# A change to a kernel

A Trainium2 kernel in raw Bass. Each change is traced through the code before it is run; then its result is given, and at the end why.

## The inputs

From the reference program:

~~~python
D_MODEL = 1024
BATCH = 1
SEQ = 1024
DEPTH = 1
N_HEADS = 8
HEAD_DIM = 64
ATTN_WIDTH = N_HEADS * HEAD_DIM
CONV_CH = D_MODEL - ATTN_WIDTH
IN_COLS = 2 * CONV_CH + 3 * ATTN_WIDTH
CONV_WIDTH = 31
ROT_DIM = HEAD_DIM // 4
ROPE_THETA = 500000.0
DILATED_PATTERNS = ((128, 1), (512, 4), (2048, 16))
N_EXPERTS = 32
TOP_K = 4
D_FF = D_MODEL
SWIGLU_LIMIT = 7.0
SWIGLU_ALPHA = 1.702
MOE_BLOCK = 128
NORM_EPS = 1e-6
kernel_name = "hybrid_conv_dilated_attn_moe_adaln"
F32 = jnp.float32
_drawn_inputs = setup_inputs
def setup_inputs(seed: int = 0) -> dict:
    key = jax.random.key(seed)
    ks = jax.random.split(key, 24)
    def nrm(k, shape, scale):
        return jax.random.normal(k, shape, F32) * scale
    x = nrm(ks[0], (BATCH, SEQ, D_MODEL), 1.0)
    c = nrm(ks[1], (BATCH, D_MODEL), 1.0)
    positions = (jax.random.randint(ks[2], (BATCH, 1), 0, 4096, dtype=jnp.int32)
                 + jnp.arange(SEQ, dtype=jnp.int32)[None, :])
    return {
        "x": x,
        "c": c,
        "positions": positions,
        "w_ada": nrm(ks[3], (DEPTH, D_MODEL, 6 * D_MODEL), 0.5 * D_MODEL ** -0.5),
        "b_ada": nrm(ks[4], (DEPTH, 6 * D_MODEL), 0.02),
        "g_mix": 1.0 + nrm(ks[5], (DEPTH, D_MODEL), 0.05),
        "w_in": nrm(ks[6], (DEPTH, D_MODEL, IN_COLS), D_MODEL ** -0.5),
        "conv_w": nrm(ks[7], (DEPTH, CONV_WIDTH, 1, CONV_CH), CONV_WIDTH ** -0.5),
        "conv_b": nrm(ks[8], (DEPTH, CONV_CH), 0.02),
        "conv_ln_g": 1.0 + nrm(ks[9], (DEPTH, CONV_CH), 0.05),
        "conv_ln_b": nrm(ks[10], (DEPTH, CONV_CH), 0.02),
        "w_out": nrm(ks[11], (DEPTH, D_MODEL, D_MODEL), D_MODEL ** -0.5),
        "g_ffn": 1.0 + nrm(ks[12], (DEPTH, D_MODEL), 0.05),
        "w_router": nrm(ks[13], (DEPTH, D_MODEL, N_EXPERTS), D_MODEL ** -0.5),
        "b_router": nrm(ks[14], (DEPTH, N_EXPERTS), 0.01),
        "w_gu": nrm(ks[15], (DEPTH, N_EXPERTS, D_MODEL, 2 * D_FF), D_MODEL ** -0.5),
        "b_gu": nrm(ks[16], (DEPTH, N_EXPERTS, 2 * D_FF), 0.02),
        "w_down": nrm(ks[17], (DEPTH, N_EXPERTS, D_FF, D_MODEL), D_FF ** -0.5),
        "b_down": nrm(ks[18], (DEPTH, N_EXPERTS, D_MODEL), 0.02),
        "g_final": 1.0 + nrm(ks[19], (D_MODEL,), 0.05),
    }
def setup_inputs(seed=0):
    import zlib
    import numpy as np
    out = dict(_drawn_inputs(seed))
    spreads = {}
    factors = {'g_mix': 3.934,
     'conv_b': 6.215,
     'conv_ln_g': 4.508,
     'conv_ln_b': 21.65,
     'b_router': 13.891,
     'b_gu': 8.0,
     'b_down': 24.442,
     'g_ffn': 2.859}
    for name, (base, spread) in spreads.items():
        noise = np.random.default_rng([zlib.crc32(name.encode()), seed]).standard_normal(out[name].shape)
        drawn = base * np.exp(spread * noise) if base else spread * noise
        out[name] = __import__('jax').numpy.asarray(drawn.astype(out[name].dtype))
    for name, factor in factors.items():
        out[name] = (out[name] * factor).astype(out[name].dtype)
    return out
~~~

## The kernel

This version passes the check below. Parts that the changes do not touch are left out, as marked.

~~~python
import math
from contextlib import ExitStack
import numpy as np
import concourse.bass as bass
from concourse import mybir
F32 = mybir.dt.float32
BF16 = mybir.dt.bfloat16
I32 = mybir.dt.int32
U32 = mybir.dt.uint32
ALU = mybir.AluOpType
ACT = mybir.ActivationFunctionType
AX_X = mybir.AxisListType.X
P = 128
T = 1024
TT = T // P
D = 1024
KD = D // P
HALF = 512
CH = 512
CT = CH // P
TAPS = 31
PADDED = T + TAPS - 1
HEADS = 8
HD = 64
ROT = 16
THETA = 500000.0
QT = HEADS * HD // P
NE = 32
TOPK = 4
LIMIT = 7.0
ALPHA = 1.702
EPS = 1e-6
PIECE = 256
SLOTS = 256
WIDTHS = tuple(range(64, SLOTS + 1, 32))
CLASSES = len(WIDTHS)
MORE = 16
VISITS = NE + MORE
NEVER = 8192.0
RING = 12
RING1 = 8
BIG = 1e30
FT = D // P
LINKS_PER_VISIT = 7
ROUND = 12582912.0
TWO_PI_A = 6.28125
TWO_PI_B = float(np.float32(round((2 * math.pi - 6.28125) * 2**20) / 2**20))
TWO_PI_C = float(2 * math.pi - TWO_PI_A - TWO_PI_B)
class Chain:
    def __init__(self, engine, sem):
        self.engine, self.sem, self.count, self.base = engine, sem, 0, 0
    def loop(self, turn, per):
        self.start, self.per = self.count, per
        self.base = turn * per
    def end(self, times):
        assert self.count - self.start == self.per, (self.count - self.start, self.per)
        self.base = (times - 1) * self.per
    def mark(self, ins):
        self.count += 1
        ins.then_inc(self.sem, 1)
    def wait(self):
        self.engine.wait_ge(self.sem, self.base + self.count)
    def __call__(self, ins):
        self.mark(ins)
        self.wait()
def decoder_layer(nc, x, c, positions, w_ada, b_ada, g_mix, w_in, conv_w, conv_b, conv_ln_g, conv_ln_b,
                  w_out, g_ffn, w_router, b_router, w_gu, b_gu, w_down, b_down, g_final, out):
    ctx = ExitStack()
    with ctx:
        def sb(name, shape, dt=F32):
            return ctx.enter_context(nc.sbuf_tensor(name, shape, dt))
        def sem(name):
            return ctx.enter_context(nc.semaphore(name))
        xn_rows = nc.dram_tensor("xn_rows", (T, D), F32).ap()
        sum_rows = nc.dram_tensor("sum_rows", (T + SLOTS, D), F32).ap()
        ring = sb("ring", [P, RING, KD, PIECE])
        high = ring[:, RING1:RING].rearrange("p s k n -> p (s k n)")
        qT = high[:, 0:QT * T].rearrange("p (f t) -> p f t", f=QT)
        kT = high[:, QT * T:2 * QT * T].rearrange("p (f t) -> p f t", f=QT)
        at_h = 0
        at_u = at_h + KD * T
        at_y = at_u + CT * PADDED
        at_v = at_y + CT * T
        at_trig = at_v + TT * HALF
        at_mask = at_trig + 2 * T
        arena = sb("arena", [P, at_mask + T])
        def part(start, size, **dims):
            view = arena[:, start:start + size]
            if dims:
                (name, n), = dims.items()
                view = view.rearrange(f"p ({name} n) -> p {name} n", **{name: n})
            return view
# ... lines 93 to 113 left out
        h2T = [part(at_v + i * D, D, k=KD) for i in range(2)]
        acc_sb = [part(at_v + 2 * D + i * D, D) for i in range(2)]
        square = part(at_trig, D)
        b_down_sb = arena[0:NE, at_trig + D:at_trig + 2 * D]
        gate2_b = part(at_u + 2 * D, D)
        g_cols = part(at_u + 3 * D, TT * NE * 4).bitcast(BF16).rearrange("p (t e n) -> p t e n", t=TT, e=NE)
        gates = part(at_mask, TT * NE, t=TT)
        place = part(at_mask + TT * NE, TT * NE, t=TT)
        g_rest = part(at_mask + 2 * TT * NE, TT * NE, t=TT)
        is_before = part(at_y, MORE * NE, o=MORE)
        more_before = part(at_y + MORE * NE, MORE * NE, o=MORE)
        xT = part(at_v, KD * SLOTS, k=KD)
        got = [part(at_v + 2 * D + b * D, D) for b in range(2)]
        actT = part(at_y, FT * SLOTS, k=FT)
        yT = part(at_y + FT * SLOTS, KD * SLOTS, k=KD)
        y_nat = [part(at_h + b * D, D) for b in range(2)]
        onehot = part(at_h + 2 * D, TT * SLOTS // 2).bitcast(BF16).rearrange("p (t n) -> p t n", t=TT)
        g_buf, u_buf, s_buf, t_buf = (part(at_h + 3 * D + i * 2 * SLOTS, 2 * SLOTS, k=2) for i in range(4))
        fin = part(at_u, 4 * D, t=4)
        fin_square = part(at_y, D)
        g_fin_b = part(at_v, D)
# ... lines 135 to 140 left out
        C_ADA, C_MIX, C_FFN, C_CB, C_LG, C_LB = 8, 56, 64, 72, 76, 80
        conv_cols = sb("conv_cols", [P, TAPS * CT])
        bgu = sb("bgu", [P, NE, 2 * FT])
# ... lines 144 to 182 left out
        bias_e = sb("bias_e", [P, 2 * FT])
# ... lines 184 to 186 left out
        look = sb("look", [P, 2, 2])
        here = sb("here", [P, 2, 2])
# ... lines 189 to 195 left out
        v_int = sb("v_int", [P, 2, VISITS + 1], I32)
        o_tmp = sb("o_tmp", [P, 4, MORE])
        n_vis = sb("n_vis", [P, 1], I32)
        bank = [ctx.enter_context(nc.psum_tensor(f"bank{i}", [P, HALF], F32)) for i in range(4)]
        wide = [ctx.enter_context(nc.psum_tensor(f"wide{i}", [P, 2 * HALF], F32)) for i in range(2)]
        def half(i):
            return bank[i][:, :] if i < 4 else wide[(i - 4) // 2][:, (i % 2) * HALF:(i % 2 + 1) * HALF]
        list_ps = half(7)[:, 0:16].rearrange("p (b n) -> p b n", b=2)
        names = """small_loaded consts_made idents_made iotas_made chain_pool chain_dve
# ... lines 205 to 209 left out
            gate2_loaded b_down_loaded mixed mix_read x1_made ssq2_made rstd2_made xn_made xn_turned h2_low h2_high
            logits_summed top_made exp4_made picked_made gatesT_made bd_summed bd_read acc_made
            placed counted settles tables_ready zeros_made
            list_made list_summed gather_ready gathered_a gathered_b x2_turned x2_made
            pair_summed g_made pair_read t_made s_made act_made y_summed y_copied y_turned y_made
            scattered_a scattered_b g_final_loaded fin_ssq fin_rstd fin_made""".split()
        S = {n: sem(n) for n in names}
        dense_loaded = [sem(f"dense_loaded{i}") for i in range(RING1)]
        x_loaded = [sem(f"x_loaded{t}") for t in range(TT)]
        x_back = [sem(f"x_back{b}") for b in range(2)]
        xn_stored = [sem(f"xn_stored{b}") for b in range(2)]
        acc_stored = [sem(f"acc_stored{b}") for b in range(2)]
        fin_loaded = [sem(f"fin_loaded{b}") for b in range(4)]
        fin_stored = [sem(f"fin_stored{b}") for b in range(4)]
        piece_loaded = [sem(f"piece_loaded{i}") for i in range(RING)]
        def columns(w, first):
            return w[:, first:first + PIECE].rearrange("(k p) n -> p k n", p=P)
        def rows(v, n=P):
            return v.rearrange("(q p) -> q p", p=n)
        dense = [(columns(w_ada, i * PIECE), "mod_summed", i + 1) for i in range(8)]
        AG = len(dense)
        dense += [(columns(w_in, first), "ag_summed", used)
                  for first, used in ((0, 7), (CH, 8), (PIECE, 15), (CH + PIECE, 16))]
        QK = len(dense)
# ... lines 234 to 237 left out
        dense += [(columns(w_ada, (20 + i) * PIECE), "gates_summed", 5 + i) for i in range(4)]
        OUT = len(dense)
        dense += [(columns(w_out, i * PIECE), "mixed", TT) for i in range(4)]
        def dense_piece(n):
            return ring[:, n % RING1]
        def ring_slot(i):
            return (i + 6) % RING
        block = ctx.enter_context(nc.Block())
        @block.sync
        def _(sp):
            for t in range(TT):
                sp.dma_start(x_in[:, t, :], x[t * P:(t + 1) * P, :]).then_inc(x_loaded[t], 16)
            for n, (src, _, _) in enumerate(dense):
                if n >= RING1:
                    sp.wait_ge(S[dense[n - RING1][1]], dense[n - RING1][2])
                sp.dma_start(dense_piece(n), src).then_inc(dense_loaded[n % RING1], 16)
            def expert_piece(e, i):
                w, first = (w_gu, (i // 2) * PIECE + (i % 2) * D) if i < 8 else (w_down, (i - 8) * PIECE)
                return w[bass.ds(e, 1), :, first:first + PIECE].rearrange("a (k p) n -> p (a k) n", p=P)
            for i in range(RING):
                slot = ring_slot(i)
                if slot < RING1:
                    last = max(n for n in range(len(dense)) if n % RING1 == slot)
                    sp.wait_ge(S[dense[last][1]], dense[last][2])
                else:
                    sp.wait_ge(S["scored"], TT * HEADS)
                sp.dma_start(ring[:, slot], expert_piece(0, i)).then_inc(piece_loaded[i], 16)
            sp.wait_ge(S["tables_ready"], 1)
            with sp.Fori(1, VISITS) as v:
                cls = sp.value_load(v_int[0:1, 1, bass.ds(v, 1)], min_val=0, max_val=CLASSES)
                with sp.If(cls > 0):
                    e = sp.value_load(v_int[0:1, 0, bass.ds(v, 1)], min_val=0, max_val=NE - 1)
                    for i in range(RING):
                        if i < 8:
                            sp.wait_ge(S["pair_summed"], v * FT + (2 * (i // 2 + 1) - FT))
                        else:
                            sp.wait_ge(S["y_summed"], v * KD + (2 * (i - 7) - KD))
                        sp.dma_start(ring[:, ring_slot(i)], expert_piece(e, i)).then_inc(piece_loaded[i], 16)
            for t in range(TT):
                sp.wait_ge(S["fin_made"], t + 1)
                sp.dma_start(out[t * P:(t + 1) * P, :], fin[:, t % 4, :]).then_inc(fin_stored[t % 4], 16)
            for b in range(4):
                sp.wait_ge(fin_stored[b], 16 * TT // 4)
        @block.gpsimd
        def _(pool):
            link = Chain(pool, S["chain_pool"])
            G = nc.gpsimd
            def diagonal(m, view, value, base, pattern):
                link(G.affine_select(out=view, in_=view, compare_op=ALU.not_equal, fill=value, base=base, pattern=pattern,
                                     channel_multiplier=1))
# ... lines 288 to 313 left out
            def rsqrt_mean(t, sums, mean, result, ready, done):
                pool.wait_ge(S[ready], t + 1)
                link(G.tensor_scalar(mean[:, t:t + 1], sums[:, t:t + 1], 1.0 / D, EPS, ALU.mult, ALU.add))
                G.tensor_tensor(result[:, t:t + 1], mean[:, t:t + 1], minus_half[:, :], ALU.pow).then_inc(S[done], 1)
            for t in range(TT):
                rsqrt_mean(t, ssq, mean_sq, rstd, "ssq_made", "rstd_made")
            def reload(t):
                pool.dma_start(x_again[:, t % 2, :], x[t * P:(t + 1) * P, :]).then_inc(x_back[t % 2], 16)
# ... lines 322 to 354 left out
            def settle(before=None):
                if before is not None:
                    pool.wait_ge(S["settles"], before)
                G.tensor_tensor(settled[:, :], minus_half[0:1, :], minus_half[0:1, :], ALU.add).then_inc(S["settles"], 1)
            def gather(n, before=None):
                pool.wait_ge(S["gather_ready"], n + 1)
                settle(before)
                for b, done in enumerate(("gathered_a", "gathered_b")):
                    pool.indirect_dma_start(got[b], None, xn_rows, bass.IndirectOffsetOnAxis(ap=gather_i[:, b:b + 1], axis=0),
                                            bounds_check=T - 1, oob_is_err=False).then_inc(S[done], 16)
            def scatter(n):
                for b, done in enumerate(("scattered_a", "scattered_b")):
                    pool.wait_ge(S["y_made"], n * 4 + (2 * b + 2))
                    settle(n * 3 + (b + 1))
                    pool.indirect_dma_start(sum_rows, bass.IndirectOffsetOnAxis(ap=scatter_i[:, b:b + 1], axis=0), y_nat[b], None,
                                            bounds_check=T + SLOTS - 1, oob_is_err=True, compute_op=ALU.add).then_inc(S[done], 16)
            gather(0)
            with pool.Fori(0, VISITS) as v:
                cls = pool.value_load(v_int[0:1, 1, bass.ds(v, 1)], min_val=0, max_val=CLASSES)
                with pool.If(cls > 0):
                    scatter(v)
                    gather(v + 1, v * 3 + 3)
            n = pool.value_load(n_vis[0:1, 0:1], min_val=NE, max_val=VISITS)
            scatter(n)
            pool.wait_ge(S["scattered_a"], n * 16 + 32)
            settle(n * 3 + 3)
            pool.wait_ge(S["scattered_b"], n * 16 + 32)
# ... lines 382 to 391 left out
        def _(act):
            A = nc.scalar
# ... lines 394 to 453 left out
            def copy_attn(qt):
                act.wait_ge(S["attn_turned"], qt + 1)
                A.copy(attnT[:, :, qt * P:(qt + 1) * P], half(3).rearrange("p (f t) -> p f t", f=QT)).then_inc(S["attn_made"], 1)
            ITEMS = TT * HEADS
# ... lines 458 to 484 left out
            def turn_x(n):
                for k in range(KD):
                    if k % 2 == 0:
                        act.wait_ge(S["x2_turned"], n * 4 + (k // 2 + 1))
                    ins = A.activation(xT[:, k, :], wide[0][:, (k % 4) * SLOTS:(k % 4 + 1) * SLOTS], ACT.Identity,
                                       scale=scale2[:, k:k + 1], bias=mod2[:, k:k + 1])
                    if k % 2:
                        ins.then_inc(S["x2_made"], 1)
            act.wait_ge(S["tables_ready"], 1)
            for m in range(2):
                A.copy(yT[:, m, 0:1], yT[:, m, 1:2]).then_inc(S["y_copied"], 1)
            turn_x(0)
            with act.Fori(0, VISITS) as v:
                cls = act.value_load(v_int[0:1, 1, bass.ds(v, 1)], min_val=0, max_val=CLASSES)
                with act.If(cls > 0):
                    for j in range(FT):
                        act.wait_ge(S["g_made"], v * FT + (j + 1))
                        A.activation(s_buf[:, j % 2, :], g_buf[:, j % 2, :], ACT.Sigmoid, scale=ALPHA).then_inc(S["s_made"], 1)
                    turn_x(v + 1)
                    for m in range(KD):
                        act.wait_ge(S["y_summed"], v * KD + (m + 1))
                        A.copy(yT[:, m, :], half(6 + m % 2)[:, 0:SLOTS]).then_inc(S["y_copied"], 1)
            for t in range(TT):
                act.wait_ge(fin_loaded[t % 4], 16 * (t // 4 + 1))
                if t >= 1:
# ... lines 510 to 512 left out
        def _(dve):
            link = Chain(dve, S["chain_dve"])
            V = nc.vector
# ... lines 516 to 640 left out
            ITEMS = TT * HEADS
# ... lines 642 to 759 left out
            link(V.tensor_copy(g_cols[:, :, :, 5], g_rest))
            for b in range(2):
                dve.wait_ge(acc_stored[b], 16 * TT // 2)
            for buf in (got[0], got[1], part(at_y, 4 * D)):
                V.memset(buf, 0.0)
            V.tensor_copy(here[:, 0, :], slot_id[:, :])
            link(V.memset(wide[1][:, :], 0.0))
            for ps in bank:
                V.memset(ps[:, :], 0.0).then_inc(S["pair_read"], 1)
            dve.wait_ge(S["pair_read"], 4)
            V.memset(o_tmp[:, 3, :], 0.0).then_inc(S["tables_ready"], 1)
            def write_list(n):
                e = dve.value_load(v_int[0:1, 0, bass.ds(n, 1)], min_val=0, max_val=NE - 1)
                V.tensor_copy(g_e[:, :, :], g_cols[:, :, bass.ds(e, 1), :].rearrange("p t a n -> p t (a n)"))
                link(V.tensor_scalar(place_e[:, :], place[:, :, bass.ds(e, 1)].rearrange("p t a -> p (t a)"),
                                     v_tab[:, 2, bass.ds(n, 1)], None, ALU.subtract))
                for t in range(TT):
                    ins = V.tensor_scalar(onehot[:, t, :], iota_b[:, :], place_e[:, t:t + 1], None, ALU.is_equal)
                ins.then_inc(S["list_made"], 1)
            def read_list(n):
                dve.wait_ge(S["list_summed"], n + 1)
                link(V.tensor_copy(list_sb[:, :, :], list_ps))
                V.tensor_tensor(look[:, 0, :], list_sb[:, :, 0], list_sb[:, :, 1], ALU.add)
                V.tensor_tensor(list_sb[:, :, 6], slot_id[:, :], list_sb[:, :, 2], ALU.mult)
                link(V.tensor_tensor(look[:, 1, :], list_sb[:, :, 3], list_sb[:, :, 4], ALU.add))
                V.tensor_tensor(list_sb[:, :, 7], slot_id[:, :], list_sb[:, :, 6], ALU.subtract)
                link(V.tensor_tensor(look[:, 1, :], look[:, 1, :], list_sb[:, :, 5], ALU.add))
                link(V.tensor_tensor(look[:, 0, :], look[:, 0, :], list_sb[:, :, 7], ALU.add))
                V.tensor_copy(gather_i[:, :], look[:, 0, :]).then_inc(S["gather_ready"], 1)
            def shift_lists(v):
                dve.wait_ge(S["scattered_a"], v * 16 + 16)
                dve.wait_ge(S["scattered_b"], v * 16 + 16)
                V.tensor_copy(scatter_i[:, :], here[:, 0, :])
                link(V.tensor_copy(gone_g[:, :], here[:, 1, :]))
            def y_out(n):
                for i in range(4):
                    b, h = i // 2, i % 2
                    dve.wait_ge(S["y_turned"], n * 4 + (i + 1))
                    hs = slice(h * HALF, (h + 1) * HALF)
                    V.scalar_tensor_tensor(out=y_nat[b][:, hs], in0=half(4 + h), scalar=gone_g[:, b:b + 1], in1=gate2_b[:, hs],
                                           op0=ALU.mult, op1=ALU.mult).then_inc(S["y_made"], 1)
            def finish_pair(v, j):
                dve.wait_ge(S["s_made"], v * FT + (j + 1))
                dve.wait_ge(S["t_made"], v * FT + (j + 1))
                V.tensor_tensor(actT[:, j, :], t_buf[:, j % 2, :], s_buf[:, j % 2, :], ALU.mult).then_inc(S["act_made"], 1)
            write_list(0)
            read_list(0)
            with dve.Fori(0, VISITS) as v:
                cls = dve.value_load(v_int[0:1, 1, bass.ds(v, 1)], min_val=0, max_val=CLASSES)
                with dve.If(cls > 0):
                    link.loop(v, LINKS_PER_VISIT)
                    e = dve.value_load(v_int[0:1, 0, bass.ds(v, 1)], min_val=0, max_val=NE - 1)
                    shift_lists(v)
                    V.tensor_copy(here[:, :, :], look[:, :, :])
                    link(V.tensor_copy(bias_e[:, :], bgu[:, bass.ds(e, 1), :].rearrange("p a j -> p (a j)")))
                    write_list(v + 1)
                    for j in range(FT):
                        if j == 2:
                            y_out(v)
                        if j == 4:
                            read_list(v + 1)
                        ps = bank[j % 4]
                        dve.wait_ge(S["pair_summed"], v * FT + (j + 1))
                        V.tensor_scalar(g_buf[:, j % 2, :], ps[:, 0:SLOTS], bias_e[:, j:j + 1], LIMIT, ALU.add,
                                        ALU.min).then_inc(S["g_made"], 1)
                        V.tensor_scalar(u_buf[:, j % 2, :], ps[:, SLOTS:2 * SLOTS], bias_e[:, FT + j:FT + j + 1], LIMIT + 1,
                                        ALU.add, ALU.min).then_inc(S["pair_read"], 1)
                        if j >= 1:
                            finish_pair(v, j - 1)
                        dve.wait_ge(S["pair_read"], v * FT + (j + 5))
                        V.scalar_tensor_tensor(out=t_buf[:, j % 2, :], in0=u_buf[:, j % 2, :], scalar=1.0 - LIMIT, in1=g_buf[:, j % 2, :],
                                               op0=ALU.max, op1=ALU.mult).then_inc(S["t_made"], 1)
                    finish_pair(v, FT - 1)
            n = dve.value_load(n_vis[0:1, 0:1], min_val=NE, max_val=VISITS)
            link.end(n)
            shift_lists(n)
# ... lines 836 to 842 left out
        def _(pe):
            M = nc.tensor
            def piece(n):
                pe.wait_ge(dense_loaded[n % RING1], 16 * (n // RING1 + 1))
                return dense_piece(n)
            def product(ps, pairs):
                pairs = list(pairs)
                for i, (w, m) in enumerate(pairs):
                    ins = M.matmul(ps, w, m, start=i == 0, stop=i == len(pairs) - 1)
                return ins
# ... lines 853 to 867 left out
            def mod_rows(first):
                for i in range(4):
                    w = piece(first + i)
                    product(wide[0][:, i * PIECE:(i + 1) * PIECE], ((c_bc[:, k, :], w[:, k, :]) for k in range(KD))).then_inc(S["gates_summed"], 1)
# ... lines 872 to 930 left out
            ITEMS = TT * HEADS
# ... lines 932 to 1019 left out
            def make_list(n):
                pe.wait_ge(S["list_made"], n + 1)
                for b in range(2):
                    ins = product(list_ps[:, b, :], ((onehot[:, t, b * P:(b + 1) * P], g_e[:, t, :]) for t in range(TT)))
                ins.then_inc(S["list_summed"], 1)
            def turn_x(n, first):
                pe.wait_ge(S["gathered_a"], n * 16 + 16)
                pe.wait_ge(S["gathered_b"], n * 16 + 16)
                for q in range(4):
                    if q >= 2:
                        pe.wait_ge(S["x2_made"], n * 4 + (q - 1))
                    elif not first:
                        pe.wait_ge(S["y_made"], n * 4 + (q - 1))
                    for k in (2 * q, 2 * q + 1):
                        for b in range(2):
                            at = (k % 4) * SLOTS + b * P
                            ins = M.transpose(wide[0][:, at:at + P], got[b][:, k * P:(k + 1) * P], ident[:, :])
                    ins.then_inc(S["x2_turned"], 1)
            def turn_y(n):
                pe.wait_ge(S["y_copied"], n * KD + 2)
                pe.wait_ge(S["x2_made"], n * 4 + 4)
                for i in range(4):
                    b, h = i // 2, i % 2
                    if i >= 2:
                        pe.wait_ge(S["y_made"], n * 4 + (i - 1))
                    for m in range(4):
                        ins = M.transpose(half(4 + h)[:, m * P:(m + 1) * P], yT[:, 4 * h + m, b * P:(b + 1) * P], ident[:, :])
                    ins.then_inc(S["y_turned"], 1)
            def visit(v, n):
                for j in range(FT):
                    if j == 0:
                        pe.wait_ge(S["x2_made"], v * 4 + 4)
                    if j == 2:
                        turn_y(v)
                    if j == 4:
                        make_list(v + 1)
                    if j % 2 == 0:
                        pe.wait_ge(piece_loaded[j], v * 16 + 16)
                        pe.wait_ge(piece_loaded[j + 1], v * 16 + 16)
                    pe.wait_ge(S["pair_read"], v * FT + (j + 1))
                    for half_p in range(2):
                        w = ring[:, ring_slot(2 * (j // 2) + half_p)]
                        ins = product(bank[j % 4][:, half_p * SLOTS:half_p * SLOTS + n],
                                      ((w[:, k, (j % 2) * P:(j % 2 + 1) * P], xT[:, k, 0:n]) for k in range(KD)))
                    ins.then_inc(S["pair_summed"], 1)
                turn_x(v + 1, False)
                pe.wait_ge(S["act_made"], v * FT + FT)
                for m in range(KD):
                    if m % 2 == 0:
                        pe.wait_ge(piece_loaded[8 + m // 2], v * 16 + 16)
                    pe.wait_ge(S["y_copied"], v * KD + (m + 1))
                    if m == 1:
                        pe.wait_ge(S["gather_ready"], v + 2)
                    w = ring[:, ring_slot(8 + m // 2)]
                    product(half(6 + m % 2)[:, 0:n],
                            ((w[:, k, (m % 2) * P:(m % 2 + 1) * P], actT[:, k, 0:n]) for k in range(FT))).then_inc(S["y_summed"], 1)
            pe.wait_ge(S["tables_ready"], 1)
            make_list(0)
            turn_x(0, True)
# ... lines 1079 to 1085 left out
_IN = ("x", "c", "positions", "w_ada", "b_ada", "g_mix", "w_in", "conv_w", "conv_b", "conv_ln_g", "conv_ln_b", "w_out", "g_ffn",
       "w_router", "b_router", "w_gu", "b_gu", "w_down", "b_down", "g_final")
_SHAPES = {"x": (T, D), "w_ada": (D, 6 * D), "w_in": (D, 2 * CH + 3 * HEADS * HD), "w_out": (D, D), "w_router": (D, NE),
           "w_gu": (NE, D, 2 * D), "w_down": (NE, D, D), "b_down": (NE, D)}
def kernel(**inputs):
# ... lines 1091 to 1094 left out
    for name in _IN:
# ... lines 1096 to 1098 left out
        views.append(nc.dram_tensor(f"in_{name}", a.shape, mybir.dt.from_np(a.dtype), kind="ExternalInput").ap())
    out = nc.dram_tensor("out", (T, D), F32, kind="ExternalOutput").ap()
# ... lines 1101 to 1104 left out
~~~

## The check

Each version is built for the chip and then run in the instruction-level simulator with its race detector on. The run must end, and the outputs must be finite and agree with the reference within bounds. A version can fail by a data race, a semaphore race, a deadlock, NaN or inf, wrong values, a read of memory that it has not written, or a refusal by the build. The simulator fills memory that was never written with NaN and refuses most reads of bytes that still belong to an earlier tile.

## Change 1, to the kernel above

~~~diff
--- before.py
+++ after.py
@@ -4,6 +4,7 @@
 import concourse.bass as bass
 from concourse import mybir
 F32 = mybir.dt.float32
+F32R = mybir.dt.float32r
 BF16 = mybir.dt.bfloat16
 I32 = mybir.dt.int32
 U32 = mybir.dt.uint32
@@ -37,10 +38,15 @@
 MORE = 16
 VISITS = NE + MORE
 NEVER = 8192.0
-RING = 12
-RING1 = 8
+PIECES = 12
+RING = 8
+RAW = 4
+UNIT = 128
+UNITS = PIECES * PIECE // UNIT
+PAIRS = 8
 BIG = 1e30
 FT = D // P
+FEW = 128
 LINKS_PER_VISIT = 7
 ROUND = 12582912.0
 TWO_PI_A = 6.28125
@@ -52,6 +58,8 @@
     def loop(self, turn, per):
         self.start, self.per = self.count, per
         self.base = turn * per
+    def again(self):
+        self.count = self.start
     def end(self, times):
         assert self.count - self.start == self.per, (self.count - self.start, self.per)
         self.base = (times - 1) * self.per
@@ -73,19 +81,27 @@
             return ctx.enter_context(nc.semaphore(name))
         xn_rows = nc.dram_tensor("xn_rows", (T, D), F32).ap()
         sum_rows = nc.dram_tensor("sum_rows", (T + SLOTS, D), F32).ap()
-        ring = sb("ring", [P, RING, KD, PIECE])
-        high = ring[:, RING1:RING].rearrange("p s k n -> p (s k n)")
-        qT = high[:, 0:QT * T].rearrange("p (f t) -> p f t", f=QT)
-        kT = high[:, QT * T:2 * QT * T].rearrange("p (f t) -> p f t", f=QT)
+        with ExitStack() as dense_only:
+            ring = dense_only.enter_context(nc.sbuf_tensor("ring", [P, RING, KD, PIECE], F32))
+            qk = dense_only.enter_context(nc.sbuf_tensor("qk", [P, 2, QT, T], F32))
+            first_part = dense_only.enter_context(nc.sbuf_tensor("first_part", [P, KD * T], F32))
+        qT, kT = qk[:, 0], qk[:, 1]
+        raw = sb("raw", [P, RAW, KD, PIECE])
+        w_hi = sb("w_hi", [P, PAIRS, KD, UNIT], F32R)
+        w_lo = sb("w_lo", [P, PAIRS, KD, UNIT], F32R)
+        x_hi = sb("x_hi", [P, KD, SLOTS], F32R)
+        x_lo = sb("x_lo", [P, KD, SLOTS], F32R)
+        act_hi = sb("act_hi", [P, FT, SLOTS], F32R)
+        act_lo = sb("act_lo", [P, FT, SLOTS], F32R)
         at_h = 0
         at_u = at_h + KD * T
         at_y = at_u + CT * PADDED
         at_v = at_y + CT * T
         at_trig = at_v + TT * HALF
         at_mask = at_trig + 2 * T
-        arena = sb("arena", [P, at_mask + T])
+        arena = sb("arena", [P, at_mask + T - at_u])
         def part(start, size, **dims):
-            view = arena[:, start:start + size]
+            view = first_part[:, start:start + size] if start < at_u else arena[:, start - at_u:start - at_u + size]
             if dims:
                 (name, n), = dims.items()
                 view = view.rearrange(f"p ({name} n) -> p {name} n", **{name: n})
@@ -114,7 +130,7 @@
         h2T = [part(at_v + i * D, D, k=KD) for i in range(2)]
         acc_sb = [part(at_v + 2 * D + i * D, D) for i in range(2)]
         square = part(at_trig, D)
-        b_down_sb = arena[0:NE, at_trig + D:at_trig + 2 * D]
+        b_down_sb = arena[0:NE, at_trig + D - at_u:at_trig + 2 * D - at_u]
         gate2_b = part(at_u + 2 * D, D)
         g_cols = part(at_u + 3 * D, TT * NE * 4).bitcast(BF16).rearrange("p (t e n) -> p t e n", t=TT, e=NE)
         gates = part(at_mask, TT * NE, t=TT)
@@ -122,13 +138,13 @@
         g_rest = part(at_mask + 2 * TT * NE, TT * NE, t=TT)
         is_before = part(at_y, MORE * NE, o=MORE)
         more_before = part(at_y + MORE * NE, MORE * NE, o=MORE)
-        xT = part(at_v, KD * SLOTS, k=KD)
+        xT = part(at_u, KD * SLOTS, k=KD)
+        y_nat = [part(at_v + b * D, D) for b in range(2)]
         got = [part(at_v + 2 * D + b * D, D) for b in range(2)]
-        actT = part(at_y, FT * SLOTS, k=FT)
-        yT = part(at_y + FT * SLOTS, KD * SLOTS, k=KD)
-        y_nat = [part(at_h + b * D, D) for b in range(2)]
-        onehot = part(at_h + 2 * D, TT * SLOTS // 2).bitcast(BF16).rearrange("p (t n) -> p t n", t=TT)
-        g_buf, u_buf, s_buf, t_buf = (part(at_h + 3 * D + i * 2 * SLOTS, 2 * SLOTS, k=2) for i in range(4))
+        yT = part(at_y, KD * SLOTS, k=KD)
+        g_buf, u_buf, s_buf, t_buf = (part(at_y + KD * SLOTS + i * 2 * SLOTS, 2 * SLOTS, k=2) for i in range(4))
+        onehot = part(at_trig, TT * SLOTS // 2).bitcast(BF16).rearrange("p (t n) -> p t n", t=TT)
+        zeros = part(at_trig + D, SLOTS)
         fin = part(at_u, 4 * D, t=4)
         fin_square = part(at_y, D)
         g_fin_b = part(at_v, D)
@@ -210,18 +226,18 @@
             gate2_loaded b_down_loaded mixed mix_read x1_made ssq2_made rstd2_made xn_made xn_turned h2_low h2_high
             logits_summed top_made exp4_made picked_made gatesT_made bd_summed bd_read acc_made
             placed counted settles tables_ready zeros_made
-            list_made list_summed gather_ready gathered_a gathered_b x2_turned x2_made
-            pair_summed g_made pair_read t_made s_made act_made y_summed y_copied y_turned y_made
+            list_made list_summed gather_ready gathered_a gathered_b x2_turned x2_made x_hi_made x_lo_made
+            w_hi_made w_lo_dve w_lo_pool pair_summed g_made pair_read t_made s_made p_made act_made y_summed y_copied y_turned y_made
             scattered_a scattered_b g_final_loaded fin_ssq fin_rstd fin_made""".split()
         S = {n: sem(n) for n in names}
-        dense_loaded = [sem(f"dense_loaded{i}") for i in range(RING1)]
+        dense_loaded = [sem(f"dense_loaded{i}") for i in range(RING)]
         x_loaded = [sem(f"x_loaded{t}") for t in range(TT)]
         x_back = [sem(f"x_back{b}") for b in range(2)]
         xn_stored = [sem(f"xn_stored{b}") for b in range(2)]
         acc_stored = [sem(f"acc_stored{b}") for b in range(2)]
         fin_loaded = [sem(f"fin_loaded{b}") for b in range(4)]
         fin_stored = [sem(f"fin_stored{b}") for b in range(4)]
-        piece_loaded = [sem(f"piece_loaded{i}") for i in range(RING)]
+        raw_loaded = [sem(f"raw_loaded{i}") for i in range(RAW)]
         def columns(w, first):
             return w[:, first:first + PIECE].rearrange("(k p) n -> p k n", p=P)
         def rows(v, n=P):
@@ -238,41 +254,55 @@
         dense += [(columns(w_ada, (20 + i) * PIECE), "gates_summed", 5 + i) for i in range(4)]
         OUT = len(dense)
         dense += [(columns(w_out, i * PIECE), "mixed", TT) for i in range(4)]
-        def dense_piece(n):
-            return ring[:, n % RING1]
-        def ring_slot(i):
-            return (i + 6) % RING
+        def dense_slot(n):
+            return (n + 2) % RING
+        def piece_of(u):
+            return (2 * (u // 4) + u % 2, (u // 2) % 2) if u < 2 * FT else (8 + (u - 2 * FT) // 2, u % 2)
+        def on_pool(u):
+            return u % 4 == 3
+        def made_dve(u):
+            return u + 1 - (u + 1) // 4
+        def made_pool(u):
+            return (u + 1) // 4
+        def unit_raw(u):
+            i, h = piece_of(u)
+            return raw[:, i % RAW, :, h * UNIT:(h + 1) * UNIT]
+        DVE_UNITS, POOL_UNITS = made_dve(UNITS - 1), made_pool(UNITS - 1)
+        few_classes = WIDTHS.index(FEW) + 1
         block = ctx.enter_context(nc.Block())
         @block.sync
         def _(sp):
             for t in range(TT):
                 sp.dma_start(x_in[:, t, :], x[t * P:(t + 1) * P, :]).then_inc(x_loaded[t], 16)
             for n, (src, _, _) in enumerate(dense):
-                if n >= RING1:
-                    sp.wait_ge(S[dense[n - RING1][1]], dense[n - RING1][2])
-                sp.dma_start(dense_piece(n), src).then_inc(dense_loaded[n % RING1], 16)
+                if n >= RING:
+                    sp.wait_ge(S[dense[n - RING][1]], dense[n - RING][2])
+                sp.dma_start(ring[:, dense_slot(n)], src).then_inc(dense_loaded[n % RING], 16)
             def expert_piece(e, i):
                 w, first = (w_gu, (i // 2) * PIECE + (i % 2) * D) if i < 8 else (w_down, (i - 8) * PIECE)
                 return w[bass.ds(e, 1), :, first:first + PIECE].rearrange("a (k p) n -> p (a k) n", p=P)
-            for i in range(RING):
-                slot = ring_slot(i)
-                if slot < RING1:
-                    last = max(n for n in range(len(dense)) if n % RING1 == slot)
-                    sp.wait_ge(S[dense[last][1]], dense[last][2])
+            for i in range(RAW):
+                last = max(n for n in range(len(dense)) if dense_slot(n) == i)
+                sp.wait_ge(S[dense[last][1]], dense[last][2])
+                sp.dma_start(raw[:, i], expert_piece(0, i)).then_inc(raw_loaded[i], 16)
+            def load(v, e, i):
+                old = (i - RAW) % PIECES
+                last = max(u for u in range(UNITS) if piece_of(u)[0] == old)
+                if on_pool(last):
+                    sp.wait_ge(S["w_lo_pool"], v * POOL_UNITS + made_pool(last))
                 else:
-                    sp.wait_ge(S["scored"], TT * HEADS)
-                sp.dma_start(ring[:, slot], expert_piece(0, i)).then_inc(piece_loaded[i], 16)
+                    sp.wait_ge(S["w_lo_dve"], v * DVE_UNITS + made_dve(last))
+                sp.dma_start(raw[:, i % RAW], expert_piece(e, i)).then_inc(raw_loaded[i % RAW], 16)
             sp.wait_ge(S["tables_ready"], 1)
-            with sp.Fori(1, VISITS) as v:
+            with sp.Fori(0, VISITS) as v:
                 cls = sp.value_load(v_int[0:1, 1, bass.ds(v, 1)], min_val=0, max_val=CLASSES)
                 with sp.If(cls > 0):
                     e = sp.value_load(v_int[0:1, 0, bass.ds(v, 1)], min_val=0, max_val=NE - 1)
-                    for i in range(RING):
-                        if i < 8:
-                            sp.wait_ge(S["pair_summed"], v * FT + (2 * (i // 2 + 1) - FT))
-                        else:
-                            sp.wait_ge(S["y_summed"], v * KD + (2 * (i - 7) - KD))
-                        sp.dma_start(ring[:, ring_slot(i)], expert_piece(e, i)).then_inc(piece_loaded[i], 16)
+                    for i in range(RAW, PIECES):
+                        load(v, e, i)
+                    following = sp.value_load(v_int[0:1, 0, bass.ds(v + 1, 1)], min_val=0, max_val=NE - 1)
+                    for i in range(RAW):
+                        load(v, following, i)
             for t in range(TT):
                 sp.wait_ge(S["fin_made"], t + 1)
                 sp.dma_start(out[t * P:(t + 1) * P, :], fin[:, t % 4, :]).then_inc(fin_stored[t % 4], 16)
@@ -356,6 +386,15 @@
                 if before is not None:
                     pool.wait_ge(S["settles"], before)
                 G.tensor_tensor(settled[:, :], minus_half[0:1, :], minus_half[0:1, :], ALU.add).then_inc(S["settles"], 1)
+            def split_low(v, u):
+                pool.wait_ge(S["w_lo_dve"], v * DVE_UNITS + made_dve(u - 1))
+                pool.wait_ge(S["w_hi_made"], v * UNITS + (u + 1))
+                G.tensor_tensor(w_lo[:, u % PAIRS], unit_raw(u), w_hi[:, u % PAIRS], ALU.subtract).then_inc(S["w_lo_pool"], 1)
+            def split_act(v, j, width):
+                pool.wait_ge(S["p_made"], v * FT + (j + 1))
+                link(G.tensor_tensor(act_hi[:, j, 0:width], t_buf[:, j % 2, 0:width], zeros[:, 0:width], ALU.add))
+                G.tensor_tensor(act_lo[:, j, 0:width], t_buf[:, j % 2, 0:width], act_hi[:, j, 0:width],
+                                ALU.subtract).then_inc(S["act_made"], 1)
             def gather(n, before=None):
                 pool.wait_ge(S["gather_ready"], n + 1)
                 settle(before)
@@ -369,11 +408,29 @@
                     pool.indirect_dma_start(sum_rows, bass.IndirectOffsetOnAxis(ap=scatter_i[:, b:b + 1], axis=0), y_nat[b], None,
                                             bounds_check=T + SLOTS - 1, oob_is_err=True, compute_op=ALU.add).then_inc(S[done], 16)
             gather(0)
+            for u in range(PAIRS):
+                if on_pool(u):
+                    split_low(0, u)
             with pool.Fori(0, VISITS) as v:
                 cls = pool.value_load(v_int[0:1, 1, bass.ds(v, 1)], min_val=0, max_val=CLASSES)
-                with pool.If(cls > 0):
-                    scatter(v)
-                    gather(v + 1, v * 3 + 3)
+                link.loop(v, FT)
+                for width, holds in ((FEW, (cls > 0) & (cls <= few_classes)), (SLOTS, cls > few_classes)):
+                    link.again()
+                    with pool.If(holds):
+                        for j in range(FT):
+                            if j == 3:
+                                scatter(v)
+                            if j == 5:
+                                gather(v + 1, v * 3 + 3)
+                            if j >= 1:
+                                split_act(v, j - 1, width)
+                            for u in (2 * j + PAIRS, 2 * j + PAIRS + 1):
+                                if on_pool(u):
+                                    split_low(v, u)
+                        split_act(v, FT - 1, width)
+                        for u in range(PAIRS):
+                            if on_pool(u):
+                                split_low(v + 1, u)
             n = pool.value_load(n_vis[0:1, 0:1], min_val=NE, max_val=VISITS)
             scatter(n)
             pool.wait_ge(S["scattered_a"], n * 16 + 32)
@@ -490,20 +547,33 @@
                                        scale=scale2[:, k:k + 1], bias=mod2[:, k:k + 1])
                     if k % 2:
                         ins.then_inc(S["x2_made"], 1)
+                act.wait_ge(S["x2_made"], n * 4 + 4)
+                A.copy(x_hi[:, :, :], xT[:, :, :]).then_inc(S["x_hi_made"], 1)
+            def split_high(v, u):
+                i = piece_of(u)[0]
+                act.wait_ge(raw_loaded[i % RAW], v * (16 * PIECES // RAW) + 16 * (i // RAW + 1))
+                A.copy(w_hi[:, u % PAIRS], unit_raw(u)).then_inc(S["w_hi_made"], 1)
             act.wait_ge(S["tables_ready"], 1)
             for m in range(2):
                 A.copy(yT[:, m, 0:1], yT[:, m, 1:2]).then_inc(S["y_copied"], 1)
-            turn_x(0)
+            for u in range(PAIRS):
+                split_high(0, u)
+                if u == PAIRS // 2 - 1:
+                    turn_x(0)
             with act.Fori(0, VISITS) as v:
                 cls = act.value_load(v_int[0:1, 1, bass.ds(v, 1)], min_val=0, max_val=CLASSES)
-                with act.If(cls > 0):
-                    for j in range(FT):
-                        act.wait_ge(S["g_made"], v * FT + (j + 1))
-                        A.activation(s_buf[:, j % 2, :], g_buf[:, j % 2, :], ACT.Sigmoid, scale=ALPHA).then_inc(S["s_made"], 1)
-                    turn_x(v + 1)
-                    for m in range(KD):
-                        act.wait_ge(S["y_summed"], v * KD + (m + 1))
-                        A.copy(yT[:, m, :], half(6 + m % 2)[:, 0:SLOTS]).then_inc(S["y_copied"], 1)
+                for width, holds in ((FEW, (cls > 0) & (cls <= few_classes)), (SLOTS, cls > few_classes)):
+                    with act.If(holds):
+                        for j in range(FT):
+                            act.wait_ge(S["g_made"], v * FT + (j + 1))
+                            A.activation(s_buf[:, j % 2, 0:width], g_buf[:, j % 2, 0:width], ACT.Sigmoid, scale=ALPHA).then_inc(S["s_made"], 1)
+                            split_high(v, 2 * j + PAIRS)
+                            split_high(v, 2 * j + PAIRS + 1)
+                        turn_x(v + 1)
+                        for m in range(KD):
+                            act.wait_ge(S["y_summed"], v * KD + (m + 1))
+                            A.copy(yT[:, m, 0:width], half(6 + m % 2)[:, 0:width]).then_inc(S["y_copied"], 1)
+                            split_high(v + 1, m)
             for t in range(TT):
                 act.wait_ge(fin_loaded[t % 4], 16 * (t // 4 + 1))
                 if t >= 1:
@@ -760,7 +830,7 @@
             link(V.tensor_copy(g_cols[:, :, :, 5], g_rest))
             for b in range(2):
                 dve.wait_ge(acc_stored[b], 16 * TT // 2)
-            for buf in (got[0], got[1], part(at_y, 4 * D)):
+            for buf in (got[0], got[1], part(at_y, KD * SLOTS), zeros):
                 V.memset(buf, 0.0)
             V.tensor_copy(here[:, 0, :], slot_id[:, :])
             link(V.memset(wide[1][:, :], 0.0))
@@ -798,38 +868,60 @@
                     hs = slice(h * HALF, (h + 1) * HALF)
                     V.scalar_tensor_tensor(out=y_nat[b][:, hs], in0=half(4 + h), scalar=gone_g[:, b:b + 1], in1=gate2_b[:, hs],
                                            op0=ALU.mult, op1=ALU.mult).then_inc(S["y_made"], 1)
-            def finish_pair(v, j):
+            def finish_pair(v, j, width):
                 dve.wait_ge(S["s_made"], v * FT + (j + 1))
                 dve.wait_ge(S["t_made"], v * FT + (j + 1))
-                V.tensor_tensor(actT[:, j, :], t_buf[:, j % 2, :], s_buf[:, j % 2, :], ALU.mult).then_inc(S["act_made"], 1)
+                V.tensor_tensor(t_buf[:, j % 2, 0:width], t_buf[:, j % 2, 0:width], s_buf[:, j % 2, 0:width],
+                                ALU.mult).then_inc(S["p_made"], 1)
+            def split_low(v, u):
+                if not on_pool(u):
+                    dve.wait_ge(S["w_hi_made"], v * UNITS + (u + 1))
+                    V.tensor_tensor(w_lo[:, u % PAIRS], unit_raw(u), w_hi[:, u % PAIRS], ALU.subtract).then_inc(S["w_lo_dve"], 1)
+            def split_x(n):
+                dve.wait_ge(S["x_hi_made"], n + 1)
+                V.tensor_tensor(x_lo[:, :, :], xT[:, :, :], x_hi[:, :, :], ALU.subtract).then_inc(S["x_lo_made"], 1)
             write_list(0)
             read_list(0)
+            for u in range(PAIRS):
+                split_low(0, u)
+                if u == PAIRS // 2 - 1:
+                    split_x(0)
             with dve.Fori(0, VISITS) as v:
                 cls = dve.value_load(v_int[0:1, 1, bass.ds(v, 1)], min_val=0, max_val=CLASSES)
-                with dve.If(cls > 0):
-                    link.loop(v, LINKS_PER_VISIT)
-                    e = dve.value_load(v_int[0:1, 0, bass.ds(v, 1)], min_val=0, max_val=NE - 1)
-                    shift_lists(v)
-                    V.tensor_copy(here[:, :, :], look[:, :, :])
-                    link(V.tensor_copy(bias_e[:, :], bgu[:, bass.ds(e, 1), :].rearrange("p a j -> p (a j)")))
-                    write_list(v + 1)
-                    for j in range(FT):
-                        if j == 2:
-                            y_out(v)
-                        if j == 4:
-                            read_list(v + 1)
-                        ps = bank[j % 4]
-                        dve.wait_ge(S["pair_summed"], v * FT + (j + 1))
-                        V.tensor_scalar(g_buf[:, j % 2, :], ps[:, 0:SLOTS], bias_e[:, j:j + 1], LIMIT, ALU.add,
-                                        ALU.min).then_inc(S["g_made"], 1)
-                        V.tensor_scalar(u_buf[:, j % 2, :], ps[:, SLOTS:2 * SLOTS], bias_e[:, FT + j:FT + j + 1], LIMIT + 1,
-                                        ALU.add, ALU.min).then_inc(S["pair_read"], 1)
-                        if j >= 1:
-                            finish_pair(v, j - 1)
-                        dve.wait_ge(S["pair_read"], v * FT + (j + 5))
-                        V.scalar_tensor_tensor(out=t_buf[:, j % 2, :], in0=u_buf[:, j % 2, :], scalar=1.0 - LIMIT, in1=g_buf[:, j % 2, :],
-                                               op0=ALU.max, op1=ALU.mult).then_inc(S["t_made"], 1)
-                    finish_pair(v, FT - 1)
+                link.loop(v, LINKS_PER_VISIT)
+                for width, holds in ((FEW, (cls > 0) & (cls <= few_classes)), (SLOTS, cls > few_classes)):
+                    link.again()
+                    with dve.If(holds):
+                        e = dve.value_load(v_int[0:1, 0, bass.ds(v, 1)], min_val=0, max_val=NE - 1)
+                        shift_lists(v)
+                        V.tensor_copy(here[:, :, :], look[:, :, :])
+                        link(V.tensor_copy(bias_e[:, :], bgu[:, bass.ds(e, 1), :].rearrange("p a j -> p (a j)")))
+                        write_list(v + 1)
+                        for j in range(FT):
+                            if j == 2:
+                                y_out(v)
+                            if j == 4:
+                                read_list(v + 1)
+                            ps = bank[j % 4]
+                            dve.wait_ge(S["pair_summed"], v * FT + (j + 1))
+                            V.tensor_scalar(g_buf[:, j % 2, 0:width], ps[:, 0:width], bias_e[:, j:j + 1], LIMIT, ALU.add,
+                                            ALU.min).then_inc(S["g_made"], 1)
+                            V.tensor_scalar(u_buf[:, j % 2, 0:width], ps[:, SLOTS:SLOTS + width], bias_e[:, FT + j:FT + j + 1], LIMIT + 1,
+                                            ALU.add, ALU.min).then_inc(S["pair_read"], 1)
+                            if j >= 1:
+                                finish_pair(v, j - 1, width)
+                            if j >= 2:
+                                dve.wait_ge(S["act_made"], v * FT + (j - 1))
+                            dve.wait_ge(S["pair_read"], v * FT + (j + 5))
+                            V.scalar_tensor_tensor(out=t_buf[:, j % 2, 0:width], in0=u_buf[:, j % 2, 0:width], scalar=1.0 - LIMIT,
+                                                   in1=g_buf[:, j % 2, 0:width], op0=ALU.max, op1=ALU.mult).then_inc(S["t_made"], 1)
+                            split_low(v, 2 * j + PAIRS)
+                            split_low(v, 2 * j + PAIRS + 1)
+                        finish_pair(v, FT - 1, width)
+                        for m in range(PAIRS):
+                            split_low(v + 1, m)
+                            if m == 2:
+                                split_x(v + 1)
             n = dve.value_load(n_vis[0:1, 0:1], min_val=NE, max_val=VISITS)
             link.end(n)
             shift_lists(n)
@@ -843,8 +935,8 @@
         def _(pe):
             M = nc.tensor
             def piece(n):
-                pe.wait_ge(dense_loaded[n % RING1], 16 * (n // RING1 + 1))
-                return dense_piece(n)
+                pe.wait_ge(dense_loaded[n % RING], 16 * (n // RING + 1))
+                return ring[:, dense_slot(n)]
             def product(ps, pairs):
                 pairs = list(pairs)
                 for i, (w, m) in enumerate(pairs):
@@ -1045,34 +1137,35 @@
                     for m in range(4):
                         ins = M.transpose(half(4 + h)[:, m * P:(m + 1) * P], yT[:, 4 * h + m, b * P:(b + 1) * P], ident[:, :])
                     ins.then_inc(S["y_turned"], 1)
+            def unit_split(v, u):
+                if on_pool(u):
+                    pe.wait_ge(S["w_lo_pool"], v * POOL_UNITS + made_pool(u))
+                else:
+                    pe.wait_ge(S["w_lo_dve"], v * DVE_UNITS + made_dve(u))
+            def split_product(ps, u, hi, lo, n):
+                s = u % PAIRS
+                return product(ps, ((w[:, s, k, :], m[:, k, 0:n]) for k in range(KD) for w, m in ((w_hi, hi), (w_hi, lo), (w_lo, hi))))
             def visit(v, n):
                 for j in range(FT):
                     if j == 0:
-                        pe.wait_ge(S["x2_made"], v * 4 + 4)
+                        pe.wait_ge(S["x_lo_made"], v + 1)
                     if j == 2:
                         turn_y(v)
                     if j == 4:
                         make_list(v + 1)
-                    if j % 2 == 0:
-                        pe.wait_ge(piece_loaded[j], v * 16 + 16)
-                        pe.wait_ge(piece_loaded[j + 1], v * 16 + 16)
                     pe.wait_ge(S["pair_read"], v * FT + (j + 1))
                     for half_p in range(2):
-                        w = ring[:, ring_slot(2 * (j // 2) + half_p)]
-                        ins = product(bank[j % 4][:, half_p * SLOTS:half_p * SLOTS + n],
-                                      ((w[:, k, (j % 2) * P:(j % 2 + 1) * P], xT[:, k, 0:n]) for k in range(KD)))
+                        unit_split(v, 2 * j + half_p)
+                        ins = split_product(bank[j % 4][:, half_p * SLOTS:half_p * SLOTS + n], 2 * j + half_p, x_hi, x_lo, n)
                     ins.then_inc(S["pair_summed"], 1)
                 turn_x(v + 1, False)
                 pe.wait_ge(S["act_made"], v * FT + FT)
                 for m in range(KD):
-                    if m % 2 == 0:
-                        pe.wait_ge(piece_loaded[8 + m // 2], v * 16 + 16)
+                    unit_split(v, 2 * FT + m)
                     pe.wait_ge(S["y_copied"], v * KD + (m + 1))
                     if m == 1:
                         pe.wait_ge(S["gather_ready"], v + 2)
-                    w = ring[:, ring_slot(8 + m // 2)]
-                    product(half(6 + m % 2)[:, 0:n],
-                            ((w[:, k, (m % 2) * P:(m % 2 + 1) * P], actT[:, k, 0:n]) for k in range(FT))).then_inc(S["y_summed"], 1)
+                    split_product(half(6 + m % 2)[:, 0:n], 2 * FT + m, act_hi, act_lo, n).then_inc(S["y_summed"], 1)
             pe.wait_ge(S["tables_ready"], 1)
             make_list(0)
             turn_x(0, True)
~~~

### Trace

**Step 1. Hunks in order.**
- Constants: F32R; RING 12→8; PIECES, RAW=4, UNIT=128, UNITS=24, PAIRS=8, FEW=128.
- `Chain.again` resets `count` to `start`.
- Allocation: `ring`, `qk` and `first_part` are released, then `raw`, `w_hi`, `w_lo`, `x_hi`, `x_lo`, `act_hi`, `act_lo` are taken; `arena` loses its first part.
- Views: `b_down_sb`, `xT`, `y_nat`, `yT`, the four SwiGLU buffers, `onehot`, `zeros`.
- Semaphores: the split sems, `p_made`, `raw_loaded`.
- SP: loads into four raw slots.
- Pool: `split_low`, `split_act`, a chain loop and two width branches.
- Act: `x_hi`, `split_high`, width branches.
- DVE: memsets, `finish_pair` in place, splits, width branches.
- PE: three products per k over hi and lo.

**Step 2. Space and overlay.** Before: ring 98304 bytes plus arena 23672·4 = 94688, which is 192992. After: dense set 65536+32768+32768 = 131072; expert set 32768·3+8192·4 = 131072; arena (23672−8192)·4 = 61920; total 192992. Nothing grows. With stack allocation, raw[i] lies on ring slot i, `w_hi` on ring 4–7, `w_lo` on `qk`, and the x and act splits on `first_part`. SP waits for the last dense reader with `dense_slot(n) == i` before it loads raw[i]. Act writes `w_hi` only after `tables_ready`, which follows the `mixed` work and the accumulator stores. The overlay is ordered.

**Step 3. New arena views.** `xT` occupies at_u..+2D; `gate2_b` begins at +2D and `g_cols` at +3D, so they are disjoint. `y_nat` takes at_v..+2D and `got` the next 2D. `yT` takes at_y..+2D and the SwiGLU buffers the next 2D. `onehot` is D floats at at_trig and `zeros` follows on old `b_down_sb`. The DVE memsets come after `acc_stored`, when `b_down_sb` is finished with. `yT` and `zeros` have a writer before any read; the buffers beside them are written by column range before being read in that range.

**Step 4. Raw slots.** Does a load overwrite a unit still being read? Load i=5 replaces piece 1, units 1 and 3. Unit 3 is Pool's, so SP waits `w_lo_pool >= 6v+1`. Pool's unit 3 first waits `w_lo_dve >= 18v+made_dve(2)=18v+3`, so unit 1 is done too, and Act's reads precede both. Piece 8 (16, 17) is wholly DVE's. `raw_loaded` grows 3·16=48 per visit, and Act waits 48v+16(i//4+1). The first four loads plus `following` keep that count right, the last visit included; `v_int` has the entry v+1.

**Step 5. Split slots.** Act's unit 2j+8 reuses slot 2j%8 after `g_made` 8v+j+1, which follows `pair_summed` j+1, hence PE's last read of units 2j and 2j+1. For j=7, units 22 and 23 replace 14 and 15. Next-visit unit m replaces unit 16+m after `y_summed` m+1. PE had waited for the `w_lo` of that old unit, so the subtraction had also finished reading `w_hi`. Nothing overlaps.

**Step 6. x splits and activations.** Act's `x_hi` copy waits `x2_made >= 4n+4`, which closes its read-after-write. The transposes behind it are issued after visit v's pair products, and the Trainium skill's tensor-engine page says that matmuls complete in program order, so old `x_hi` and `x_lo` are free. `t_buf` at j≥2 waits `act_made` 8v+j−1, meaning Pool finished pair j−2. For j=0 and 1, `pair_summed` of the visit comes after PE's wait for all eight `act_made` of the last one. `finish_pair` waits `t_made` before the in-place multiply.

**Step 7. Narrow branch.** `WIDTHS.index(128)+1` is 3, covering 64, 96 and 128. Bank columns past n were memset to zero or hold older finite results; `yT` was zeroed. PE reads only 0:n of the activations. No unwritten bytes are reached here.

**Step 8. Does the queue order inside a visit cycle?** Pool j=3 scatters after DVE's `y_out` at j=2, and Pool j=5 gathers after DVE's `read_list` at j=4. DVE j=5 needs Pool's `split_act` 3 at Pool j=4; DVE j=6 needs `split_act` 4, which comes after the gather. Pool unit 11 needs DVE unit 10 at DVE j=1. Each need points backwards, so no cycle appears.

**Step 9. Operand legality.** Pool touches only SBUF. Split operands are written as F32R by Act, DVE and Pool and paired as F32R on PE. The Trainium skill does not say whether mixed F32/F32R inputs are refused; nothing here decides it.

**Step 10. The chains.** DVE in each branch has shift 1, bias 1, write 1, read 4: seven, matching LINKS_PER_VISIT, and `link.end(n)` follows its loop. Pool now has `link.loop(v, FT)` with eight links per branch. What follows Pool's loop? The lines are `n = pool.value_load(...)`, `scatter(n)`, the two scatter waits and `settle`. There is no `link.end(n)`. `base` therefore remains `v * 8`, an expression in the loop's register, and `count` remains start+8.

**Step 11. Does Pool link again afterwards?** Printed `scatter` and `settle` do not link. The lines after the last settle are left out. `rsqrt_mean` is a Pool helper with `ready` and `done` names, used visibly with `ssq_made`/`rstd_made`; the semaphores `fin_ssq` and `fin_rstd` have the same form, so the final norm most plausibly uses it. Its second line is `link(G.tensor_scalar(...))`.

**Step 12. Values if so.** Visits with cls>0 number n, between 32 and 48. With 4096 assignments over 32 experts and 256 slots each, n would normally lie near 32. After n=32, `chain_pool` stands at start+256, and the next link makes it start+257. The wait asks 8·v+start+9. With v left at 47 it is start+385; with 48, start+393. Even if the register held n, the demand would be start+265. Nobody else increments this semaphore, so Pool stops, `fin_rstd` is never raised, and SP never sees `fin_made`. Before the change Pool's `base` was 0 throughout, so the same helper worked. Left-out lines cannot contain a repair newly added by this change, since each changed line is in the diff.

**Step 13. Weighing.** Slot reuse, counts and space hold. The fault is the missing end of Pool's chain loop, certain on every schedule if the final norm links on Pool. That use is inferred from the helper and semaphore names, and a builder refusal of a loop register outside its loop is a lesser possibility. The forecast is a hang in the final norm.

Verdict before the run: it deadlocks (chance of passing: 17 in 100).

### Result

The version deadlocked.

~~~text
DeadlockException: Deadlock detected!
simulate(): machine quiescent with 14 timeline(s) still parked — deadlock:
  Core 0: PL waits for an instruction of its own.
  The program has branches, so an instruction said to be still to come may never run.
  Core 0: PL is stuck at I-913 (TensorTensor, kernel.py:347): chain_pool (Sem104) is 287 and must be >= 415. PL I-917 (TensorScalarPtr, kernel.py:346) would add 1, but comes 2 instructions after this wait, on the same engine; 6 more instructions would add to it.
  Core 0: PE is stuck 
~~~

## Trying a fix

Steps 10 to 12 found this fault. In the message, chain_pool's 287 gives start 30 with 32 visits of 8 links plus one; the demanded 415 is 8 times 47 plus 39. Pool needs `link.end(n)` before its next link, as DVE already has.

~~~diff
--- before.py
+++ after.py
@@ -433,4 +433,5 @@
                                 split_low(v + 1, u)
             n = pool.value_load(n_vis[0:1, 0:1], min_val=NE, max_val=VISITS)
+            link.end(n)
             scatter(n)
             pool.wait_ge(S["scattered_a"], n * 16 + 32)
~~~

With n = 32 the base becomes 31 times 8, or 248, and the first later link asks 248 + 39 = 287, the value reached. Each branch leaves eight links after `start`, so the assertion in `end` holds. No count or space changes. The risk is the final norm, never run before: `fin` now lies over `xT` and `g_fin_b` over `y_nat`, though the scatter waits likely order both; the outputs are also uncompared. Chance of passing: 87 in 100.

The patched version passed the check.

The run confirms that the chain counts agree and that the final norm passes in the new layout; the version was not run on a chip. The patch cures the fault and gives up nothing. The try's "start 30 with 32 visits" is one reading: 33 visits, start 22 and a register at 48 fit as well. "Never run before" is too wide: the kernel before the change passed with that norm.

## Why change 1 failed

The rule is in `Chain`: a wait asks for `base + count`, and after a loop only `end(times)` turns `base` from an expression in the loop's register into `(times - 1) * per`, where `times` is the number of trips that linked. The register follows the `VISITS` trips, while the semaphore grows only where `cls > 0`.

Before the change no printed line of Pool called `link.loop`; with `base` left at 0, its later waits matched its count. A chip would be harmed too, since the count is never reached there and the run would hang (not run).

The trace in hindsight. The forecast of a hang was right. Step 10 decided it: "There is no `link.end(n)`."

Step 11 rested on left-out lines, inferring from `fin_ssq` and `fin_rstd` that the final norm links on Pool. The blocked `TensorTensor` behind a `TensorScalarPtr`, with seven adds left, bears that out. Step 12's n near 32 was an estimate; the message fits 32 or 33.

The doubt of step 9 about mixed F32 and F32R operands is settled for the check: the builder let the failing version through to the simulator, and the patched version passed. The patched version also bears out the forecast's weighing that slot reuse, counts and space hold.

To carry over. When a change puts a semaphore-counting helper into a loop, above all one whose trips may be skipped, check that its base agrees with the trips actually taken before the same helper waits again after the loop.
